# A change to a kernel

A Trainium2 kernel in Tile. Each change is traced through the code before it is run; then its result is given, and at the end why.

## The reference

~~~python
import jax, jax.numpy as jnp
from jax import lax
import numpy as np
D_MODEL = 1024
BATCH = 1
SEQ = 1024
DEPTH = 1
CHUNK = 64
HEAD_SIZE = 64
D_RWKV = D_MODEL
N_RWKV_HEADS = D_RWKV // HEAD_SIZE
D_CONV = D_MODEL
CONV_WIDTH = 31
D_DECAY_LORA = 64
D_AAA_LORA = 64
D_GATE_LORA = 128
D_FF = 4 * D_MODEL
N_BRANCHES = 2
RMS_EPS = 1e-6
LN_EPS = 1e-5
GN_EPS = 64e-5
DECAY_OFFSET = 0.5
COL_RKV = 3 * D_RWKV
COL_GLU = 2 * D_CONV
COL_GATE = N_BRANCHES * D_MODEL
IN_COLS = COL_RKV + COL_GLU + COL_GATE
kernel_name = "hybrid_rwkv7_conformer_gated_block"
def _rmsnorm(x, g):
    xf = x.astype(jnp.float32)
    y = xf * lax.rsqrt(jnp.mean(xf * xf, axis=-1, keepdims=True) + RMS_EPS)
    return (y * g.astype(jnp.float32)).astype(x.dtype)
def _layernorm(x, g, b):
    xf = x.astype(jnp.float32)
    mu = jnp.mean(xf, axis=-1, keepdims=True)
    var = jnp.mean(jnp.square(xf - mu), axis=-1, keepdims=True)
    y = (xf - mu) * lax.rsqrt(var + LN_EPS)
    return (y * g.astype(jnp.float32) + b.astype(jnp.float32)).astype(x.dtype)
def _token_shift(z):
    return jnp.pad(z, ((0, 0), (1, 0), (0, 0)))[:, :-1]
def _heads(z):
    b, t, _ = z.shape
    return z.reshape(b, t, N_RWKV_HEADS, HEAD_SIZE)
def _wkv7_scan(r, w, k, v, kk, a):
    b, t, h, n = r.shape
    n_chunks = t // CHUNK
    def to_chunks(z):
        return jnp.moveaxis(z.astype(jnp.float32).reshape(b, n_chunks, CHUNK, h, n), (1, 2), (0, 1))
    def frame_step(S, inp):
        r_t, w_t, k_t, v_t, kk_t, a_t = inp
        sa = jnp.einsum('bhvk,bhk->bhv', S, -kk_t)
        S = (S * w_t[:, :, None, :]
             + sa[..., None] * (kk_t * a_t)[:, :, None, :]
             + v_t[..., None] * k_t[:, :, None, :])
        o_t = jnp.einsum('bhvk,bhk->bhv', S, r_t)
        return S, o_t
    def chunk_step(S, chunk_inp):
        return lax.scan(frame_step, S, chunk_inp)
    S0 = jnp.zeros((b, h, n, n), jnp.float32)
    inputs = (to_chunks(r), to_chunks(w), to_chunks(k), to_chunks(v), to_chunks(kk), to_chunks(a))
    _, o = lax.scan(chunk_step, S0, inputs)
    return jnp.moveaxis(o, (0, 1), (1, 2)).reshape(b, t, h, n)
def _rwkv7_mixer(h, r, k, v, mu_lora, w0, w1, w2, a0, a1, a2, g1, g2, k_k, k_a, r_k, ln_g, ln_b):
    dh = _token_shift(h) - h
    xw = h + dh * mu_lora[0]
    xa = h + dh * mu_lora[1]
    xg = h + dh * mu_lora[2]
    w_log = -jax.nn.softplus(-(w0 + jnp.tanh(xw @ w1) @ w2)) - DECAY_OFFSET
    decay = jnp.exp(-jnp.exp(w_log.astype(jnp.float32)))
    a = jax.nn.sigmoid(a0 + (xa @ a1) @ a2)
    g = jax.nn.sigmoid(xg @ g1) @ g2
    kk = _heads(k * k_k).astype(jnp.float32)
    kk = kk / jnp.maximum(jnp.linalg.norm(kk, axis=-1, keepdims=True), 1e-12)
    k = k * (1.0 + (a - 1.0) * k_a)
    rh, kh, vh, ah = _heads(r), _heads(k), _heads(v), _heads(a)
    o = _wkv7_scan(rh, _heads(decay), kh, vh, kk, ah)
    mu = jnp.mean(o, axis=-1, keepdims=True)
    var = jnp.mean(jnp.square(o - mu), axis=-1, keepdims=True)
    o = ((o - mu) * lax.rsqrt(var + GN_EPS)).reshape(h.shape[0], h.shape[1], D_RWKV)
    o = (o * ln_g.astype(jnp.float32) + ln_b.astype(jnp.float32)).astype(h.dtype)
    bonus = jnp.sum(rh * kh * r_k, axis=-1, keepdims=True) * vh
    o = o + bonus.reshape(o.shape)
    return o * g
def _conformer_conv_mixer(glu_in, conv_w, conv_b, ln_g, ln_b):
    u = glu_in[..., :D_CONV] * jax.nn.sigmoid(glu_in[..., D_CONV:])
    u = lax.conv_general_dilated(
        u, conv_w[:, None, :], window_strides=(1,), padding=((CONV_WIDTH - 1, 0),),
        dimension_numbers=('NWC', 'WIO', 'NWC'), feature_group_count=D_CONV) + conv_b
    u = _layernorm(u, ln_g, ln_b)
    return jax.nn.silu(u)
def setup_inputs(seed: int = 0) -> dict:
    key = jax.random.key(seed)
    ks = iter(jax.random.split(key, 40))
    L = DEPTH
    f32 = jnp.float32
    def nrm(shape, scale):
        return jax.random.normal(next(ks), shape, f32) * scale
    def unif(shape, lo, hi):
        return jax.random.uniform(next(ks), shape, f32, minval=lo, maxval=hi)
    return {
        "x": nrm((BATCH, SEQ, D_MODEL), 1.0),
        "norm_mix_g": 1.0 + nrm((L, D_MODEL), 0.05),
        "w_in": nrm((L, D_MODEL, IN_COLS), D_MODEL ** -0.5),
        "b_gate": nrm((L, COL_GATE), 0.1),
        "mu_rkv": unif((L, COL_RKV), 0.0, 1.0),
        "mu_lora": unif((L, 3, D_MODEL), 0.0, 1.0),
        "decay_w0": unif((L, D_RWKV), -3.0, 2.0),
        "decay_w1": nrm((L, D_MODEL, D_DECAY_LORA), D_MODEL ** -0.5),
        "decay_w2": nrm((L, D_DECAY_LORA, D_RWKV), 0.1),
        "aaa_a0": nrm((L, D_RWKV), 0.1),
        "aaa_a1": nrm((L, D_MODEL, D_AAA_LORA), D_MODEL ** -0.5),
        "aaa_a2": nrm((L, D_AAA_LORA, D_RWKV), 0.5 * D_AAA_LORA ** -0.5),
        "gate_g1": nrm((L, D_MODEL, D_GATE_LORA), D_MODEL ** -0.5),
        "gate_g2": nrm((L, D_GATE_LORA, D_RWKV), D_GATE_LORA ** -0.5),
        "k_k": 0.85 + nrm((L, D_RWKV), 0.05),
        "k_a": 1.0 + nrm((L, D_RWKV), 0.05),
        "r_k": nrm((L, N_RWKV_HEADS, HEAD_SIZE), 0.1),
        "ln_x_g": 1.0 + nrm((L, D_RWKV), 0.05),
        "ln_x_b": nrm((L, D_RWKV), 0.02),
        "w_rwkv_proj": nrm((L, D_RWKV, D_MODEL), D_RWKV ** -0.5),
        "conv_w": nrm((L, CONV_WIDTH, D_CONV), CONV_WIDTH ** -0.5),
        "conv_b": nrm((L, D_CONV), 0.02),
        "conv_ln_g": 1.0 + nrm((L, D_CONV), 0.05),
        "conv_ln_b": nrm((L, D_CONV), 0.02),
        "w_conv_proj": nrm((L, D_CONV, D_MODEL), D_CONV ** -0.5),
        "w_out": nrm((L, D_MODEL, D_MODEL), D_MODEL ** -0.5),
        "norm_ff_g": 1.0 + nrm((L, D_MODEL), 0.05),
        "w_ff1": nrm((L, D_MODEL, D_FF), D_MODEL ** -0.5),
        "w_ff2": nrm((L, D_FF, D_MODEL), 0.5 * D_FF ** -0.5),
        "norm_final_g": 1.0 + nrm((D_MODEL,), 0.05),
    }
def reference(x, norm_mix_g, w_in, b_gate, mu_rkv, mu_lora, decay_w0, decay_w1, decay_w2,
              aaa_a0, aaa_a1, aaa_a2, gate_g1, gate_g2, k_k, k_a, r_k, ln_x_g, ln_x_b,
              w_rwkv_proj, conv_w, conv_b, conv_ln_g, conv_ln_b, w_conv_proj, w_out,
              norm_ff_g, w_ff1, w_ff2, norm_final_g):
    b, t, _ = x.shape
    for l in range(DEPTH):
        h = _rmsnorm(x, norm_mix_g[l])
        proj = h @ w_in[l]
        rkv = proj[..., :COL_RKV]
        glu_in = proj[..., COL_RKV:COL_RKV + COL_GLU]
        gate_logits = proj[..., COL_RKV + COL_GLU:] + b_gate[l]
        rkv = rkv + (_token_shift(rkv) - rkv) * mu_rkv[l]
        r = rkv[..., :D_RWKV]
        k = rkv[..., D_RWKV:2 * D_RWKV]
        v = rkv[..., 2 * D_RWKV:]
        a_out = _rwkv7_mixer(h, r, k, v, mu_lora[l], decay_w0[l], decay_w1[l], decay_w2[l],
                             aaa_a0[l], aaa_a1[l], aaa_a2[l], gate_g1[l], gate_g2[l],
                             k_k[l], k_a[l], r_k[l], ln_x_g[l], ln_x_b[l])
        c_out = _conformer_conv_mixer(glu_in, conv_w[l], conv_b[l], conv_ln_g[l], conv_ln_b[l])
        gates = jax.nn.sigmoid(gate_logits).reshape(b, t, N_BRANCHES, D_MODEL)
        merged = gates[:, :, 0] * (a_out @ w_rwkv_proj[l]) + gates[:, :, 1] * (c_out @ w_conv_proj[l])
        x = x + merged @ w_out[l]
        h2 = _rmsnorm(x, norm_ff_g[l])
        x = x + jnp.square(jax.nn.relu(h2 @ w_ff1[l])) @ w_ff2[l]
    return _rmsnorm(x, norm_final_g)
_drawn_inputs = setup_inputs
def setup_inputs(seed=0):
    import zlib
    import numpy as np
    out = dict(_drawn_inputs(seed))
    spreads = {}
    factors = {'b_gate': 3.61,
     'aaa_a0': 4.065,
     'k_k': 46.693,
     'k_a': 3.643,
     'ln_x_g': 4.235,
     'ln_x_b': 8.0,
     'conv_b': 4.549,
     'conv_ln_g': 3.055,
     'conv_ln_b': 8.0,
     'norm_ff_g': 3.24}
    for name, (base, spread) in spreads.items():
        noise = np.random.default_rng([zlib.crc32(name.encode()), seed]).standard_normal(out[name].shape)
        drawn = base * np.exp(spread * noise) if base else spread * noise
        out[name] = __import__('jax').numpy.asarray(drawn.astype(out[name].dtype))
    for name, factor in factors.items():
        out[name] = (out[name] * factor).astype(out[name].dtype)
    return out
~~~

## The kernel

This version passes the check below. Parts that the changes do not touch are left out, as marked.

~~~python
import math
from contextlib import ExitStack
import numpy as np
import concourse.bass as bass
import concourse.tile as tile
from concourse import mybir
from concourse._compat import with_exitstack
F32 = mybir.dt.float32
F32R = mybir.dt.float32r
AF = mybir.ActivationFunctionType
ALU = mybir.AluOpType
PSUM = bass.MemoryType.PSUM
DRAM = bass.MemoryType.DRAM
P = 128
T = 1024
NK = 8
SEG = 512
NSEG = 2
NCH = 8
CW = 31
TICK = 1800.0
GAP = 2000.0
DSHARE = 0.95
NT = 24
W_LB = 2
W_XZ = 2
N_SUB = 2
TRACE = True
KAPPA = math.exp(-0.5)
LN2 = math.log(2.0)
RMS_EPS = 1e-6
LN_EPS = 1e-5
GN_EPS = 64e-5
VEC_NAMES = [
# ... lines 35 to 37 left out
VOFF = {n: 8 * i for i, n in enumerate(VEC_NAMES)}
NVEC = 8 * len(VEC_NAMES)
C_GM = 0
C_SM = C_GM + 128
C_M16 = C_SM + SEG
C_ID = C_M16 + 64
C_ON = C_ID + 128
NCONST = C_ON + 128
C_BO = NCONST
# ... lines 47 to 61 left out
def tile_hybrid_block(ctx: ExitStack, tc: tile.TileContext, xT, win, wap, wcp, wop, wf1, wf2,
# ... lines 63 to 65 left out
    class Ordered:
        def __init__(self, engine, price, on):
            self.engine = engine
            self.price = price
            self.on = on
            self.last = None
            self.work = 0.0
        def __getattr__(self, name):
            f = getattr(self.engine, name)
            def issue(*a, **k):
                ins = f(*a, **k)
                self.work += self.price(*a, **k)
                if self.on:
                    if self.last is not None:
                        tc.add_manual_dep(ins.ins, self.last.name, mybir.DependencyInfo(
                            mybir.DependencyClass.NoSync, mybir.DependencyReason.DATA), reason="order")
                    self.last = ins.ins
                else:
                    self.last = None
                return ins
            return issue
    def width(ap):
        return math.prod(ap.shape[1:])
    def mm_price(o, l, r, **k):
        n = width(r) / 2.4
        if r.dtype == F32:
            n *= 2 if l.shape[0] <= 64 and width(l) <= 64 else 4
        return n
    def ew_price(*a, **k):
        return 60 + width(k["out"] if "out" in k else a[0]) / 0.96
# ... lines 96 to 99 left out
    cp = ctx.enter_context(tc.tile_pool(name="cp", bufs=1))
    big = ctx.enter_context(tc.tile_pool(name="big", bufs=2))
    wp = ctx.enter_context(tc.tile_pool(name="wp", bufs=2))
    gp = ctx.enter_context(tc.tile_pool(name="gp", bufs=3, space=PSUM))
    lp = ctx.enter_context(tc.tile_pool(name="lp", bufs=1, space=PSUM))
    mp = ctx.enter_context(tc.tile_pool(name="mp", bufs=2, space=PSUM))
    chp = ctx.enter_context(tc.tile_pool(name="chp", bufs=1, space=PSUM))
    op = ctx.enter_context(tc.tile_pool(name="op", bufs=1, space=PSUM))
    dr = ctx.enter_context(tc.tile_pool(name="dr", bufs=1, space=DRAM))
    def dtile(name, shape):
        return dr.tile(shape, F32, tag=name, name=name)
# ... lines 111 to 119 left out
    NSCR = 2
# ... lines 121 to 123 left out
    cst = cp.tile([P, NCONST], F32, tag="cst", name="cst")
    vt = cp.tile([P, NVEC], F32, tag="vt", name="vt")
    cw = cp.tile([P, NK, CW], F32, tag="cw", name="cw")
    nps = ExitStack()
    np_ = nps.enter_context(tc.tile_pool(name="np", bufs=1))
    xt = np_.tile([P, NK, T], F32, tag="xt", name="xt")
# ... lines 130 to 132 left out
    bones = np_.tile([P, P], F32, tag="bones", name="bones")
# ... lines 134 to 143 left out
    bias = cp.tile([P, 2], F32, tag="bias", name="bias")
    pool.memset(bias[:, 0:1], GN_EPS)
    pool.memset(bias[:, 1:2], math.log(256.0))
    bonr = cp.tile([P, P], F32R, tag="bonr", name="bonr")
    act.activation(bonr, bones, AF.Copy)
    def v(n, i):
        return vt[:, VOFF[n] + i : VOFF[n] + i + 1]
    drv = {}
    def derive(name, src, n, s1, s2):
        t = cp.tile([P, n], F32, tag=name, name=name)
        dve.tensor_scalar(out=t, in0=vt[:, VOFF[src] : VOFF[src] + n], scalar1=s1, scalar2=s2,
                          op0=ALU.mult, op1=ALU.add)
        drv[name] = t
# ... lines 157 to 167 left out
    cws = cp.tile([P, NK, 16], F32, tag="cws", name="cws")
# ... lines 169 to 171 left out
    def dv(n, i):
        return drv[n][:, i : i + 1]
    def gev(name):
        return wp.tile([P, SEG], F32, tag="gev", name=name)
    nload = [0]
    def load_weight(src):
        raw = wp.tile([P, 4, P], F32, tag="raw", name="raw")
        sync.dma_start(raw, src)
        def halve():
            hi = wp.tile([P, 4, P], F32R, tag="whi", name="whi")
            lo = wp.tile([P, 4, P], F32R, tag="wlo", name="wlo")
            act.activation(hi, raw, AF.Copy)
            eng = pool if nload[0] % 2 else dve
            nload[0] += 1
            eng.tensor_tensor(out=lo, in0=raw, in1=hi.bitcast(F32), op=ALU.subtract)
            return hi, lo
        return halve
    def split(hi, lo, src, eng=None):
        act.activation(hi, src, AF.Copy)
        (eng or dve).tensor_tensor(out=lo, in0=src, in1=hi.bitcast(F32), op=ALU.subtract)
    WAIT = "wait"
    def stream(pick):
        after = []
        def halves():
            while True:
                u = pick()
                if u is None:
                    return
                if u is WAIT:
                    yield WAIT, None, None
                elif callable(u):
                    yield u, None, None
                else:
                    for kh in range(2):
                        yield u, kh, load_weight(u[0][:, 4 * kh : 4 * kh + 4, :])
        def follow():
            todo = after[:]
            after.clear()
            for f in todo:
                g = f()
                if g is not None:
                    after.append(g)
        ahead = halves()
        q = []
        def fetch():
            while len(q) < 2 and not (q and q[-1][0] is WAIT):
                e = next(ahead, None)
                if e is None:
                    return
                q.append(list(e) + [None])
        def halve_next():
            if q and q[0][1] is not None and q[0][3] is None:
                q[0][3] = q[0][2]()
        fetch()
        while True:
# ... lines 227 to 244 left out
            if kh == 0:
                ps = {s: gp.tile([P, SEG], F32, tag="g", name="g") for s in segs}
# ... lines 247 to 263 left out
    def run(units):
        todo = list(units)
        for _ in stream(lambda: todo.pop(0) if todo else None):
            pass
    def gemm(wsrc, rhs, evac, segs=(0, 1)):
        run([(wsrc, rhs, evac, segs)])
    def wview(w, m):
        return w[m].rearrange("p (k c) -> p k c", c=P)
    def rms_scale(acc, eps):
        ps = lp.tile([P, SEG], F32, tag="l", name="l")
        pe.matmul(ps, ones, acc, start=True, stop=True)
        rs = acc
        dve.tensor_scalar(out=rs, in0=ps, scalar1=eps, scalar2=None, op0=ALU.add)
        act.activation(rs, rs, AF.Ln)
        act.activation(rs, rs, AF.Exp, scale=-0.5)
        return rs
    TP = T + 2
    hhi = big.tile([P, NK, TP], F32R, tag="big", name="hhi")
    hlo = big.tile([P, NK, TP], F32R, tag="big", name="hlo")
    with nps:
        zc = np_.tile([P, NK, 2], F32, tag="zc", name="zc")
        zd = np_.tile([P, 520], F32, tag="zd", name="zd")
# ... lines 286 to 289 left out
        for s in range(NSEG):
            sl = slice(s * SEG, (s + 1) * SEG)
            acc = np_.tile([P, SEG], F32, tag="acc", name="acc", bufs=2)
            for kt in range(NK):
                sq = np_.tile([P, SEG], F32, tag="sq", name="sq", bufs=3)
# ... lines 295 to 300 left out
            for kt in range(NK):
                h = np_.tile([P, SEG], F32, tag="h", name="h", bufs=3)
# ... lines 303 to 308 left out
    def hrhs(kt, s):
        a = 1 + s * SEG
        return hhi[:, kt, a : a + SEG], hlo[:, kt, a : a + SEG]
    H0, H1 = slice(0, 64), slice(64, 128)
    with ExitStack() as st:
        sp = st.enter_context(tc.tile_pool(name="sp", bufs=1))
        tp = st.enter_context(tc.tile_pool(name="tp", bufs=5))
        rp = st.enter_context(tc.tile_pool(name="rp", bufs=3))
        qp = st.enter_context(tc.tile_pool(name="qp", bufs=4))
        def t2k(name):
            return tp.tile([P, SEG], F32, tag="t2k", name=name)
        def lps():
            return lp.tile([P, SEG], F32, tag="l", name="l")
        def ch(ap):
            return ap.rearrange("p (c t) -> p c t", t=64)
        def lora1(wsrc, mus, ncols, evac):
            ps = [gp.tile([P, SEG], F32, tag="g", name="g") for _ in range(NSEG)]
            for kh in range(2):
                raw = wp.tile([P, 4, P], F32, tag="raw", name="raw")
                sync.dma_start(raw, wsrc[:, 4 * kh : 4 * kh + 4, :])
                for cur in (True, False):
# ... lines 330 to 337 left out
                    whi = wp.tile([P, 4, P], F32R, tag="whi", name="whi")
                    wlo = wp.tile([P, 4, P], F32R, tag="wlo", name="wlo")
# ... lines 340 to 353 left out
        def zt(tag, name, dt=F32R):
            return [qp.tile([P, SEG], dt, tag=tag, name=f"{name}{i}") for i in range(NSEG)]
        def decay_and_a():
# ... lines 357 to 359 left out
            for tgt, src, hi, lo in ((sw, w2a2[0:64], H0, H1), (sa, w2a2[64:128], H1, H0)):
                for i in range(NSEG):
                    cs = slice(i * SEG, (i + 1) * SEG)
                    raw = qp.tile([P, SEG], F32, tag="pl", name="zraw")
                    sync.dma_start(raw[H0], src[:, cs])
                    sync.dma_start(raw[H1], src[:, cs])
                    full = qp.tile([P, SEG], F32R, tag="mr", name="zfull")
                    act.activation(full[lo], raw[lo], AF.Copy)
                    act.activation(tgt[i][hi], raw[hi], AF.Copy)
                    dve.tensor_tensor(out=tgt[i][lo], in0=raw[lo], in1=full.bitcast(F32)[lo], op=ALU.subtract)
            def ev(s, ps):
                act.activation(xw[s][H0], ps[H0], AF.Tanh)
                act.activation(xw[s][H1], ps[H1], AF.Copy)
                for r1, own, other in ((r1w, H0, H1), (r1a, H1, H0)):
                    act.activation(r1[s][own], xw[s][own], AF.Copy)
                    act.activation(r1[s][other], xw[s][own], AF.Copy)
                    dve.tensor_tensor(out=r2[s][own], in0=xw[s][own], in1=r1[s].bitcast(F32)[own],
                                      op=ALU.subtract)
            yield from lora1(wa1, [(0, 0), (1, 64)], 64, ev)
            ZA.append((sw, sa, r1w, r1a, r2))
        ZA = []
        def second_layer(_):
            sw, sa, r1w, r1a, r2 = ZA[0]
            for p in range(NK):
                i, cs = p // 4, slice((p % 4) * P, (p % 4 + 1) * P)
                for s in range(NSEG):
                    sl = slice(s * SEG, (s + 1) * SEG)
                    pss = []
                    for wt_, r1, own in ((sw, r1w, H0), (sa, r1a, H1)):
                        ps = mp.tile([P, SEG], F32, tag="m", name="za")
                        pe.matmul(ps, wt_[i][:, cs], r1[s], start=True, stop=False)
                        pe.matmul(ps, wt_[i][own, cs], r2[s][own], start=False, stop=True)
                        pss.append(ps)
                    yield
                    for ps, nm, dst in zip(pss, ("hw0", "ha0"), (z_d, al_d)):
                        t = qp.tile([P, SEG], F32, tag="pr", name="za")
                        act.activation(t, ps, AF.Tanh, bias=dv(nm, p), scale=0.5)
                        if dst is z_d:
                            dve.tensor_scalar(out=t, in0=t, scalar1=0.5, scalar2=0.5, op0=ALU.mult, op1=ALU.add)
                        sync.dma_start(dst[p][:, sl], t)
        def gate_lora():
            def ev(s, ps):
                t = gev("xg")
                act.activation(t, ps, AF.Tanh, scale=0.5)
                dve.tensor_scalar(out=t, in0=t, scalar1=0.5, scalar2=0.5, op0=ALU.mult, op1=ALU.add)
                sync.dma_start(tg_d[:, s * SEG : (s + 1) * SEG], t)
            yield from lora1(g1, [(2, 0)], 128, ev)
        RKV = {}
        def u_rkv(p, which):
            base = "rkv".index(which)
            last = sp.tile([P, 1], F32, tag="last", name="last", bufs=2)
            def evac(s, ps):
                sh = sp.tile([P, SEG + 1], F32, tag="sh", name="sh")
                if s == 0:
                    dve.memset(sh[:, 0:1], 0.0)
                else:
                    dve.tensor_copy(sh[:, 0:1], last)
                act.activation(sh[:, 1 : SEG + 1], ps, AF.Copy, scale=v("mur", 8 * base + p))
                def rest():
                    t = rp.tile([P, SEG], F32, tag=which, name=which)
                    dve.scalar_tensor_tensor(out=t, in0=ps, scalar=dv("omu", 8 * base + p),
                                             in1=sh[:, 0:SEG], op0=ALU.mult, op1=ALU.add)
                    if s == 0:
                        dve.tensor_copy(last, sh[:, SEG : SEG + 1])
                    RKV[which, NSEG * p + s] = t
                return lambda: rest
            return (wview(win, 8 * base + p), hrhs, evac, (0, 1))
        D = {}
        def parts(src):
            hi = sp.tile([P, SEG], F32R, tag="hsh", name="hsh")
            act.activation(hi, src, AF.Copy)
            lo = sp.tile([P, SEG], F32R, tag="hsl", name="hsl")
            return src, hi, lo
        def parts_lo(src, hi, lo):
            pool.tensor_tensor(out=lo, in0=src, in1=hi.bitcast(F32), op=ALU.subtract)
        def headsum(src, hi, lo):
            ps = lps()
            pe.matmul(ps, bonr, hi, start=True, stop=False)
            pe.matmul(ps, bonr, lo, start=False, stop=True)
            return ps
        def prep(i):
# ... lines 441 to 443 left out
            E = D[i] = {"q": [{}, {}]}
# ... lines 445 to 450 left out
            yield
            hs = parts(sq)
            wt = sp.tile([P, NCH, 65], F32, tag="wt", name="wt")
            pool.memset(wt[:, :, 0:1], 1.0)
            yield
            parts_lo(*hs)
            cum = t2k("cum")
            dve.tensor_tensor_scan(out=cum, data0=scanmask, data1=sg, initial=0.0,
                                   op0=ALU.mult, op1=ALU.add)
            yield
            act.activation(wt[:, :, 1:65], ch(cum), AF.Exp, scale=-KAPPA)
            yield
            ps = headsum(*hs)
            iw = cum
            act.activation(iw, cum, AF.Exp, scale=KAPPA)
# ... lines 466 to 468 left out
            wc = E["wc"] = sp.tile([P, NCH, 1], F32, tag="wc", name="wc", bufs=3)
            pool.tensor_copy(wc, wt[:, :, 64:65])
            yield
            act.activation(rn, rn, AF.Ln)
            yield
            act.activation(rn, rn, AF.Exp, scale=-0.5, bias=bias[:, 1:2])
            yield
            kk = rn
            dve.scalar_tensor_tensor(out=kk, in0=k, scalar=v("kk", p), in1=rn, op0=ALU.mult, op1=ALU.mult)
            kka = sg
# ... lines 479 to 482 left out
            bk = E["bk"] = sp.tile([P, NCH, 2, 64], F32, tag="bk", name="bk")
# ... lines 484 to 492 left out
            yield
            hs = parts(rkk)
            dve.tensor_tensor(out=bk[:, :, 1, :], in0=ch(k2), in1=ch(iw), op=ALU.mult)
            def probe(q):
                qs = slice(4 * q, 4 * q + 4)
                pr = E["q"][q]["pr"] = qp.tile([P, 4, 2, 64], F32, tag="pr", name="pr")
                dve.tensor_tensor(out=pr[:, :, 0, :], in0=ch(kk)[:, qs, :], in1=wt[:, qs, 0:64], op=ALU.mult)
                dve.tensor_tensor(out=pr[:, :, 1, :], in0=ch(r)[:, qs, :], in1=wt[:, qs, 1:65], op=ALU.mult)
            E["probe"] = probe
            yield
            parts_lo(*hs)
            probe(0)
            yield
            yield
            ps = headsum(*hs)
            yield
            need("v", i)
# ... lines 510 to 513 left out
        def v_tm(i):
            vv = RKV["v", i]
            pv = mp.tile([P, 4, P], F32, tag="m", name="pv")
# ... lines 517 to 520 left out
            for q in range(2):
                sav = qp.tile([P, 4, P], F32, tag="sav", name="sav")
                stv = qp.tile([P, 2, 4, 64], F32, tag="stv", name="stv")
                for par in range(2):
                    src = pv[64 * par : 64 * par + 64, 2 * q : 2 * q + 2, :]
                    act.activation(sav[64:128, par:4:2, :], src, AF.Copy)
                    act.activation(stv[64:128, 0, par:4:2, :], src[:, :, 0:64], AF.Copy)
                    act.activation(stv[0:64, 1, par:4:2, :], src[:, :, 64:128], AF.Copy)
                    if par == 0:
                        yield
                D[i]["q"][q].update(sav=sav, stv=stv)
                if i % NSEG == 0 and q == 0:
                    pool.memset(stv[0:64, 0, 0, :], 0.0)
                    pool.memset(stv[64:128, 1, 0, :], 0.0)
                yield
        def front(i, q):
            E = D[i]
# ... lines 538 to 541 left out
            pt = mp.tile([P, 4, P], F32, tag="m", name="pt")
# ... lines 543 to 546 left out
            bkt = Q["bkt"] = qp.tile([P, 4, P], F32, tag="bkt", name="bkt")
            act.activation(bkt, pt, AF.Copy)
            pl = Q["pl"] = qp.tile([P, 2, 4, 64], F32, tag="pl", name="pl")
            act.activation(pl[0:64, 0], pr[0:64, :, 0, :], AF.Copy)
            act.activation(pl[64:128, 1], pr[64:128, :, 0, :], AF.Copy)
            if q == 0:
                E["lt"] = sp.tile([P, NCH, 64], F32, tag="lt", name="lt", bufs=2)
# ... lines 554 to 556 left out
            mr = Q["mr"] = qp.tile([P, 2, 4, 64], F32, tag="mr", name="mr")
            qs = slice(4 * q, 4 * q + 4)
            def mk(a, rows):
                return gm[rows, a : a + 1, :].to_broadcast([rows.stop - rows.start, 4, 64])
            for h in range(2):
                rows = slice(64 * h, 64 * h + 64)
                pg = mp.tile([P, 4, P], F32, tag="m", name="pg")
# ... lines 564 to 570 left out
                dve.tensor_tensor(out=mr[:, h], in0=pg[:, :, 64:128], in1=mk(1, slice(0, 128)), op=ALU.mult)
        def front0(i):
            yield from front(i, 0)
        def front1(i):
            yield from front(i, 1)
        def invert(i):
            E = D[i]
            lt = E["lt"]
            sl_, sx, sz = scr_l[i % NSCR], scr_x[i % NSCR], scr_z[i % NSCR]
            def mat(d, h):
                return d.rearrange("(c h r) -> h c r", h=2, r=4160)[h][:, 0:4096].rearrange(
                    "c (s t) -> s c t", t=64)
            def blk(d):
                return d.rearrange("(q r) -> q r", r=1040)[:, 0:1024].rearrange(
                    "q (s t) -> q s t", t=64)[:, :, 0:16]
            xb = sp.tile([64, 16, 16], F32, tag="xb", name="xb")
# ... lines 587 to 589 left out
            lm = sp.tile([P, NCH, 64], F32, tag="lm", name="lm")
            yield
            dve.tensor_tensor(out=lm, in0=lt, in1=m16.unsqueeze(1).to_broadcast([P, NCH, 64]), op=ALU.mult)
            lb = sp.tile([64, 16, 16], F32, tag="lb", name="lb")
# ... lines 594 to 596 left out
            tmp = sp.tile([64, 16, 16], F32, tag="tmpb", name="tmpb")
            for j in range(15):
# ... lines 599 to 601 left out
                pool.tensor_tensor(out=tmp[:, 0:nr, 0:ncol], in0=lcol, in1=xrow, op=ALU.mult)
                pool.tensor_tensor(out=xb[:, j + 1 : 16, 0:ncol], in0=xb[:, j + 1 : 16, 0:ncol],
                                   in1=tmp[:, 0:nr, 0:ncol], op=ALU.add)
                if j % N_SUB == N_SUB - 1:
                    yield
            zb = lb
            pool.tensor_copy(zb, xb.rearrange("q a b -> q b a"))
            sync.dma_start(blk(sx), xb)
            yield
            sync.dma_start(blk(sz), zb)
            xz = sp.tile([P, 2, NCH, 64], F32, tag="xz", name="xz")
# ... lines 613 to 621 left out
            t1 = lm
            act.activation(t1, ps, AF.Copy)
            yield
            px = mp.tile([P, NCH, 32], F32, tag="m", name="px")
# ... lines 626 to 632 left out
            z2 = E["z"] = sp.tile([P, NCH, 64], F32, tag="z2", name="z2", bufs=2)
            dve.tensor_tensor(out=z2, in0=z0, in1=pz, op=ALU.add)
            yield
            pt = mp.tile([P, NCH, 32], F32, tag="m", name="pt2")
# ... lines 637 to 640 left out
            for b in BOTS:
                act.activation(t2[b], pt[b], AF.Copy)
            yield
            pz2 = mp.tile([P, NCH, 32], F32, tag="m", name="pz2")
# ... lines 645 to 647 left out
            for r in TOPS:
                act.activation(z2[r, :, 32:64], pz2[r], AF.Copy)
        TOPS = [slice(64 * h, 64 * h + 32) for h in range(2)]
        BOTS = [slice(64 * h + 32, 64 * h + 64) for h in range(2)]
        def mm64(lhs, rhs):
            ps = mp.tile([P, NCH, 64], F32, tag="m", name="pi")
            for c in range(NCH):
                for h in range(2):
                    rows = slice(64 * h, 64 * h + 64)
                    pe.matmul(ps[rows, c, :], lhs[rows, c, :], rhs[rows, c, :], start=True, stop=True)
            return ps
        def chain(i):
            p, s = divmod(i, NSEG)
            E = D[i]
            z, wc = E["z"], E["wc"]
            hr = [H0, H1]
            po = op.tile([P, NCH, 64], F32, tag="o", name="po")
            for c in range(NCH):
                q, j = divmod(c, 4)
                Q = E["q"][q]
                pc = chp.tile([P, 3, 64], F32, tag="c", name="pc")
                ps1, ps2, ps3 = pc[:, 0], pc[:, 1], pc[:, 2]
                for h in range(2):
                    pe.matmul(ps1[hr[h]], Q["pl"][:, h, j, :], Q["stv"][:, h, j, :], start=True, stop=True)
                rs = sp.tile([P, 64], F32, tag="rsb", name="rsb", bufs=2)
                act.activation(rs, ps1, AF.Copy)
                for h in range(2):
                    pe.matmul(po[hr[h], c, :], Q["stv"][hr[h], h, j, :], Q["pr"][hr[h], j, 1, :],
                              start=True, stop=False)
                last = s == NSEG - 1 and c == NCH - 1
                if not last:
                    stw = sp.tile([P, 64], F32, tag="stw", name="stw", bufs=2)
                    for h in range(2):
                        act.activation(stw[hr[h]], Q["stv"][hr[h], h, j, :], AF.Copy,
                                       scale=wc[hr[h], c, 0:1])
                yield
                for h in range(2):
                    pe.matmul(ps2[hr[h]], z[hr[h], c, :], rs[hr[h]], start=True, stop=True)
                dve.tensor_copy(Q["sav"][0:64, j, 0:64], ps2[0:64])
                act.activation(Q["sav"][0:64, j, 64:128], ps2[64:128], AF.Copy)
                yield
                if not last:
                    for h in range(2):
                        pe.matmul(ps3[hr[h]], Q["bkt"][:, j, 64 * h : 64 * h + 64],
                                  Q["sav"][:, j, 64 * h : 64 * h + 64], start=True, stop=True)
                    if c < NCH - 1:
                        nq, nj = divmod(c + 1, 4)
# ... lines 695 to 701 left out
                for h in range(2):
                    pe.matmul(po[hr[h], c, :], Q["sav"][:, j, 64 * h : 64 * h + 64], Q["mr"][:, h, j, :],
                              start=False, stop=True)
                if c == NCH - 1:
                    o = E["o"] = sp.tile([P, SEG], F32, tag="gno", name="o")
                    act.activation(o, po.rearrange("p c t -> p (c t)"), AF.Copy)
                yield
        def group_norm(i):
            p, s = divmod(i, NSEG)
            sl = slice(s * SEG, (s + 1) * SEG)
            o = D[i]["o"]
            hs = parts(o)
            yield
            parts_lo(*hs)
            yield
            ps = headsum(*hs)
            yield
            dve.scalar_tensor_tensor(out=o, in0=ps, scalar=-1.0 / 64, in1=o, op0=ALU.mult, op1=ALU.add)
            yield
            sq = sp.tile([P, SEG], F32, tag="gns", name="gsq")
            act.activation(sq, o, AF.Square)
            yield
            hs = parts(sq)
            yield
            parts_lo(*hs)
            yield
            ps = headsum(*hs)
            yield
            act.activation(sq, ps, AF.Ln, scale=1.0 / 64, bias=bias[:, 0:1])
            yield
            act.activation(sq, sq, AF.Exp, scale=-0.5)
            yield
            yield
            dve.tensor_tensor(out=o, in0=o, in1=sq, op=ALU.mult)
            yield
            bn = sp.tile([P, SEG], F32, tag="gns", name="gnb")
# ... lines 738 to 745 left out
        def glu_units(p):
            U = {}
            def ev_b(s, ps):
                U[s] = gev("thb")
                act.activation(U[s], ps, AF.Tanh, scale=0.5)
            def ev_a(s, ps):
                if s == 0:
                    while convs:
                        conv_ops(1, dve.work + TICK)
                    U["u"] = sp.tile([P, 2, 16 + SEG], F32, tag="u", name="u")
                    pool.memset(U["u"][:, :, 0:16], 0.0)
                a = 16 + s * SEG // 2
                dve.scalar_tensor_tensor(
# ... lines 759 to 764 left out
        def conv(p, u):
            x0, x1 = u[:, 0], u[:, 1]
            def tap(x, a, start=0):
                return x[:, 16 - a : 16 - a + SEG]
            fa = sp.tile([P, SEG], F32, tag="fa", name="fa")
            fb = sp.tile([P, 1 + SEG], F32, tag="fb", name="fb")
            xs = sp.tile([P, 16 + SEG], F32, tag="xs", name="xs")
            pool.memset(fb[:, 0:1], 0.0)
            act.activation(fa, tap(x0, 0), AF.Copy, scale=cw[:, p, 30:31])
            act.activation(fb[:, 1:], tap(x1, 0), AF.Copy, scale=cw[:, p, 29:30])
            yield
            dve.tensor_tensor(out=xs, in0=x0, in1=x1, op=ALU.add)
# ... lines 777 to 793 left out
            for a in range(16):
                dve.scalar_tensor_tensor(out=ye[:, 1] if a == 15 else fa, in0=tap(xs, a),
                                         scalar=cws[:, p, 15 - a : 16 - a], in1=fa,
                                         op0=ALU.mult, op1=ALU.subtract if a == 0 else ALU.add)
                yield
            sync.dma_start(c_d[p], y)
        def gate_unit(n):
            m, gi = n % NK, n // NK
            gd = (ga_d, gc_d)[gi]
            def evac(s, ps):
                t = gev("gt")
                act.activation(t, ps, AF.Tanh, scale=0.5, bias=dv("hbg", 8 * gi + m))
                sync.dma_start(gd[m][:, s * SEG : (s + 1) * SEG], t)
            return (wview(win, 40 + n), hrhs, evac, (0, 1))
        done = set()
        def passed(*names):
            return lambda: all(i < 0 or (n, i) in done for n, i in names)
        todo = [(passed(), [u_rkv(0, "k"), decay_and_a, u_rkv(0, "r"), u_rkv(0, "v"), gate_lora])]
        for p in range(NK):
            if p:
                i = NSEG * p + NSEG - 1 - 3
                todo += [(passed((n, i)), [u_rkv(p, n)]) for n in "krv"]
        todo += [(lambda p=p: p == 0 or ("conv", p - 1) in done, glu_units(p)) for p in range(NK)]
        todo += [(passed(), [gate_unit(n)]) for n in range(2 * NK)]
        now = []
        def pick():
            if not now:
                n = next((j for j, (ready, _) in enumerate(todo) if ready()), None)
                if n is None:
                    return WAIT if todo else None
                now.extend(todo.pop(n)[1])
            return now.pop(0)
        G = stream(pick)
        def large(until):
            while pe.work < until:
                e = next(G, None)
                if not e:
                    return e is not None
            return True
        def need(which, i):
            while (which, i) not in RKV:
                if TRACE: print("need", which, i)
                if not next(G):
                    raise RuntimeError((which, i))
        def conv_ops(n, until):
            while convs and n > 0 and dve.work < until:
                n -= 1
                if next(convs[0], "end") == "end":
                    convs.pop(0)
        NI = NK * NSEG
        PLAN = [(2, 2, prep), (24, 0, group_norm), (15, 2, front0), (24, 2, front1), (34, 2, v_tm), (28, 2, invert)]
        PLAN = [(t % NT, d - t // NT, n, f) for n, (t, d, f) in enumerate(PLAN)]
        while not ZA:
            next(G)
        for e in (dve, act, pool):
            e.on = True
        pe0 = pe.work
        behind = 0
        n = 0
        for i in range(-2, NI + 1):
            if i == -2:
                live = [(len(PLAN), second_layer(0))]
            for t in range(NT):
                if i == NI and t > 20:
                    continue
                n += 1
                d0 = dve.work
                if t == 0 and 0 <= i < NI:
                    live.append((-1, chain(i)))
                live += [(rank, f(i + d)) for t0, d, rank, f in PLAN if t0 == t and 0 <= i + d < NI]
                live.sort(key=lambda g: g[0])
                live = [g for g in live if next(g[1], "end") != "end"]
                if TRACE and pe.work > pe0 + n * TICK: print("tick over", i, t, pe.work - pe0 - n * TICK)
                large(pe0 + n * TICK)
                if i == NI:
                    behind = 0
                conv_ops(2, d0 + TICK * DSHARE - behind)
                behind = max(0, behind + dve.work - d0 - TICK)
            if TRACE: print("step", i, len(todo), len(convs), pe.work-pe0-n*TICK)
        while convs or any(len(u) == 2 for _, u in todo):
            large(pe.work + TICK)
            conv_ops(2, dve.work + TICK)
        for e in (dve, act, pool):
            e.on = False
    lt_ = ctx.enter_context(tc.tile_pool(name="late", bufs=1))
    wk = ctx.enter_context(tc.tile_pool(name="wk", bufs=4))
    def wkt(name):
        return wk.tile([P, SEG], F32, tag="wk", name=name)
    def acts(name):
        return [(lt_.tile([P, T], F32R, tag="act", name=f"{name}h{i}", bufs=16),
                 lt_.tile([P, T], F32R, tag="act", name=f"{name}l{i}", bufs=16)) for i in range(NK)]
    def arhs(tiles):
        def f(kt, s):
            h, l = tiles[kt]
            return h[:, s * SEG : (s + 1) * SEG], l[:, s * SEG : (s + 1) * SEG]
        return f
    tas = ExitStack()
    ta_ = tas.enter_context(tc.tile_pool(name="ta", bufs=1))
    g2t = ta_.tile([P, T], F32, tag="g2t", name="g2t")
    sync.dma_start(g2t, g2)
    tg = ta_.tile([P, T], F32, tag="tg", name="tg")
    sync.dma_start(tg, tg_d)
    A = acts("a")
    for kt in range(NK):
        for s in range(NSEG):
            sl = slice(s * SEG, (s + 1) * SEG)
            large(pe.work + GAP)
            y3 = wkt("y3")
            sync.dma_start(y3, a_d[kt][:, sl])
            ps = lp.tile([P, SEG], F32, tag="l", name="l")
            pe.matmul(ps, g2t[:, kt * P : (kt + 1) * P], tg[:, sl], start=True, stop=True)
            dve.scalar_tensor_tensor(out=y3, in0=y3, scalar=v("lxb", kt), in1=ps, op0=ALU.add, op1=ALU.mult)
            split(A[kt][0][:, sl], A[kt][1][:, sl], y3, pool if kt % 2 else dve)
    while large(pe.work + 1):
        pass
    mean = [None, None]
    crs = [None, None]
    def conv_mean(s):
        sl = slice(s * SEG, (s + 1) * SEG)
        acc = lt_.tile([P, SEG], F32, tag="cmean", name="cmean", bufs=2)
# ... lines 914 to 921 left out
        ps = lp.tile([P, SEG], F32, tag="l", name="l")
        pe.matmul(ps, ones, acc, start=True, stop=True)
        act.activation(acc, ps, AF.Copy)
        mean[s] = acc
        yield
    def conv_var(s):
        sl = slice(s * SEG, (s + 1) * SEG)
        acc = lt_.tile([P, SEG], F32, tag="cvar", name="cvar", bufs=2)
# ... lines 930 to 941 left out
    chi = big.tile([P, NK, TP], F32R, tag="big", name="chi")
    clo = big.tile([P, NK, TP], F32R, tag="big", name="clo")
    def ev_pa(m):
        def f(s, ps):
            sl = slice(s * SEG, (s + 1) * SEG)
            g = wkt("ga")
            sync.dma_start(g, ga_d[m][:, sl])
            dve.scalar_tensor_tensor(out=g, in0=g, scalar=1.0, in1=ps, op0=ALU.add, op1=ALU.mult)
            sync.dma_start(y_d[m][:, sl], g)
        return f
    def conv_act(kt, s):
        sl = slice(s * SEG, (s + 1) * SEG)
        c = wkt("cn")
        sync.dma_start(c, c_d[kt][:, sl])
        dve.tensor_tensor(out=c, in0=c, in1=mean[s], op=ALU.subtract)
        dve.tensor_tensor(out=c, in0=c, in1=crs[s], op=ALU.mult)
        th = wkt("cth")
        act.activation(th, c, AF.Tanh, scale=dv("hclg", kt), bias=dv("hclb", kt))
        act.activation(c, c, AF.Identity, scale=v("clg", kt), bias=v("clb", kt))
        dve.scalar_tensor_tensor(out=c, in0=th, scalar=1.0, in1=c, op0=ALU.add, op1=ALU.mult)
        split(chi[:, kt, sl], clo[:, kt, sl], c, pool)
    def conv_branch():
        for f in (conv_mean, conv_var):
            for _ in zip(f(0), f(1)):
                yield
        for kt in range(NK):
            for s in range(NSEG):
                conv_act(kt, s)
            if kt % 2:
                yield
# ... lines 972 to 975 left out
    for _ in background:
        pass
    Y = acts("y")
    def ev_pc(m):
        def f(s, ps):
            sl = slice(s * SEG, (s + 1) * SEG)
            g = wkt("gc")
            sync.dma_start(g, gc_d[m][:, sl])
            ya = wkt("ya")
            sync.dma_start(ya, y_d[m][:, sl])
            dve.scalar_tensor_tensor(out=g, in0=g, scalar=1.0, in1=ps, op0=ALU.add, op1=ALU.mult)
            dve.scalar_tensor_tensor(out=g, in0=g, scalar=0.5, in1=ya, op0=ALU.mult, op1=ALU.add)
            split(Y[m][0][:, sl], Y[m][1][:, sl], g)
        return f
    def crhs(kt, s):
        return chi[:, kt, s * SEG : (s + 1) * SEG], clo[:, kt, s * SEG : (s + 1) * SEG]
# ... lines 992 to 994 left out
    xp = ctx.enter_context(tc.tile_pool(name="xp", bufs=1))
    x1 = [xp.tile([P, T], F32, tag=f"x1_{m}", name=f"x1_{m}") for m in range(NK)]
    nacc = [lt_.tile([P, SEG], F32, tag="cvar", name=f"nacc{s}", bufs=2) for s in range(NSEG)]
    def add_square(s, m, acc, src):
        if m == 0:
            act.activation(acc, src, AF.Square)
        else:
            t = wkt("sq")
            act.activation(t, src, AF.Square)
            dve.tensor_tensor(out=acc, in0=acc, in1=t, op=ALU.add)
    def ev_x1(m):
        def f(s, ps):
            sl = slice(s * SEG, (s + 1) * SEG)
            t = wkt("xr")
            sync.dma_start(t, xT[m * P : (m + 1) * P, sl])
            dve.scalar_tensor_tensor(out=x1[m][:, sl], in0=ps, scalar=0.5, in1=t, op0=ALU.mult, op1=ALU.add)
            add_square(s, m, nacc[s], x1[m][:, sl])
        return f
    h2h = big.tile([P, NK, TP], F32R, tag="big", name="h2h")
    h2l = big.tile([P, NK, TP], F32R, tag="big", name="h2l")
# ... lines 1015 to 1017 left out
        rs = rms_scale(nacc[s], RMS_EPS)
# ... lines 1019 to 1024 left out
    def h2rhs(kt, s):
        return h2h[:, kt, s * SEG : (s + 1) * SEG], h2l[:, kt, s * SEG : (s + 1) * SEG]
    NG = 4
    for g in range(NG):
        Fh = acts(f"f{g}_")
        def ev_f(i):
            def f(s, ps):
                sl = slice(s * SEG, (s + 1) * SEG)
                t = wkt("fr")
                act.activation(t, ps, AF.Relu)
                act.activation(t, t, AF.Square)
                split(Fh[i][0][:, sl], Fh[i][1][:, sl], t)
            return f
# ... lines 1038 to 1040 left out
        fa = [lt_.tile([P, SEG], F32, tag="cmean", name=f"fa{s}", bufs=2) for s in range(NSEG)] if lastg else None
        def ev_2(m):
            def f(s, ps):
                sl = slice(s * SEG, (s + 1) * SEG)
                dve.tensor_tensor(out=x1[m][:, sl], in0=x1[m][:, sl], in1=ps, op=ALU.add)
                if lastg:
                    add_square(s, m, fa[s], x1[m][:, sl])
            return f
# ... lines 1049 to 1067 left out
    def wl(w):
        k, m = w.shape
        return c(w.reshape(k // 1024, 8, P, m // P, P).transpose(0, 3, 2, 1, 4)).reshape(-1, P, 1024)
    def cols(a):
        return np.asarray(a).reshape(-1, P).T
    def kw(w):
        return w.reshape(8, P, w.shape[1]).transpose(1, 0, 2)
    def a(z):
        return np.asarray(z)
# ... lines 1077 to 1092 left out
def kernel(**inputs):
    import concourse.bacc as bacc
    from concourse.bass_utils import run_bass_kernel_spmd
    arrays = host_arrays(**inputs)
    nc = bacc.Bacc("TRN2", target_bir_lowering=False, num_devices=1)
    args = [nc.dram_tensor(n, z.shape, mybir.dt.from_np(z.dtype), kind="ExternalInput").ap()
            for n, z in arrays.items()]
    args.append(nc.dram_tensor("outT", (1024, 1024), F32, kind="ExternalOutput").ap())
    with tile.TileContext(nc) as tc:
        tile_hybrid_block(tc, *args)
    r = run_bass_kernel_spmd(nc, [arrays], core_ids=[0])
    return np.ascontiguousarray(r.results[0]["outT"].T).reshape(1, 1024, 1024)
~~~

## The check

Each version is built for the chip and then run in the instruction-level simulator with its race detector on. The run must end, and the outputs must be finite and agree with the reference within bounds. A version can fail by a data race, a semaphore race, a deadlock, NaN or inf, wrong values, a read of memory that it has not written, or a refusal by the build. The simulator fills memory that was never written with NaN and refuses most reads of bytes that still belong to an earlier tile. Tile gives a tile its slot at its first write; tiles of one tag take their slots in the order in which the code first writes them, while other ready work may be reordered; a deadlock over slots is found when the kernel is built.

## Change 1, to the kernel above

~~~diff
--- before.py
+++ after.py
@@ -18,7 +18,7 @@
 NSEG = 2
 NCH = 8
 CW = 31
-TICK = 1800.0
+TICK = 1850.0
 GAP = 2000.0
 DSHARE = 0.95
 NT = 24
@@ -430,8 +430,8 @@
             act.activation(hi, src, AF.Copy)
             lo = sp.tile([P, SEG], F32R, tag="hsl", name="hsl")
             return src, hi, lo
-        def parts_lo(src, hi, lo):
-            pool.tensor_tensor(out=lo, in0=src, in1=hi.bitcast(F32), op=ALU.subtract)
+        def parts_lo(src, hi, lo, eng=None):
+            (eng or dve).tensor_tensor(out=lo, in0=src, in1=hi.bitcast(F32), op=ALU.subtract)
         def headsum(src, hi, lo):
             ps = lps()
             pe.matmul(ps, bonr, hi, start=True, stop=False)
@@ -453,7 +453,7 @@
             wt = sp.tile([P, NCH, 65], F32, tag="wt", name="wt")
             pool.memset(wt[:, :, 0:1], 1.0)
             yield
-            parts_lo(*hs)
+            parts_lo(*hs, pool)
             cum = t2k("cum")
             dve.tensor_tensor_scan(out=cum, data0=scanmask, data1=sg, initial=0.0,
                                    op0=ALU.mult, op1=ALU.add)
@@ -472,6 +472,7 @@
             act.activation(rn, rn, AF.Ln)
             yield
             act.activation(rn, rn, AF.Exp, scale=-0.5, bias=bias[:, 1:2])
+            yield
             yield
             kk = rn
             dve.scalar_tensor_tensor(out=kk, in0=k, scalar=v("kk", p), in1=rn, op0=ALU.mult, op1=ALU.mult)
@@ -670,7 +671,7 @@
                 for h in range(2):
                     pe.matmul(ps1[hr[h]], Q["pl"][:, h, j, :], Q["stv"][:, h, j, :], start=True, stop=True)
                 rs = sp.tile([P, 64], F32, tag="rsb", name="rsb", bufs=2)
-                act.activation(rs, ps1, AF.Copy)
+                dve.tensor_copy(rs, ps1)
                 for h in range(2):
                     pe.matmul(po[hr[h], c, :], Q["stv"][hr[h], h, j, :], Q["pr"][hr[h], j, 1, :],
                               start=True, stop=False)
@@ -684,7 +685,7 @@
                 for h in range(2):
                     pe.matmul(ps2[hr[h]], z[hr[h], c, :], rs[hr[h]], start=True, stop=True)
                 dve.tensor_copy(Q["sav"][0:64, j, 0:64], ps2[0:64])
-                act.activation(Q["sav"][0:64, j, 64:128], ps2[64:128], AF.Copy)
+                dve.tensor_copy(Q["sav"][0:64, j, 64:128], ps2[64:128])
                 yield
                 if not last:
                     for h in range(2):
@@ -720,7 +721,6 @@
             yield
             sq = sp.tile([P, SEG], F32, tag="gns", name="gsq")
             act.activation(sq, o, AF.Square)
-            yield
             hs = parts(sq)
             yield
             parts_lo(*hs)
@@ -729,9 +729,10 @@
             yield
             act.activation(sq, ps, AF.Ln, scale=1.0 / 64, bias=bias[:, 0:1])
             yield
+            yield
             act.activation(sq, sq, AF.Exp, scale=-0.5)
-            yield
-            yield
+            for _ in range(3):
+                yield
             dve.tensor_tensor(out=o, in0=o, in1=sq, op=ALU.mult)
             yield
             bn = sp.tile([P, SEG], F32, tag="gns", name="gnb")
@@ -841,7 +842,7 @@
                 if next(convs[0], "end") == "end":
                     convs.pop(0)
         NI = NK * NSEG
-        PLAN = [(2, 2, prep), (24, 0, group_norm), (15, 2, front0), (24, 2, front1), (34, 2, v_tm), (28, 2, invert)]
+        PLAN = [(1, 2, prep), (24, 0, group_norm), (14, 2, front0), (24, 2, front1), (35, 2, v_tm), (28, 2, invert)]
         PLAN = [(t % NT, d - t // NT, n, f) for n, (t, d, f) in enumerate(PLAN)]
         while not ZA:
             next(G)
~~~

### Trace

1. Hunks in order.
 - `TICK` 1800 to 1850: how much GEMM work `large` pulls per tick.
 - `parts_lo` gains `eng`, default `dve`: touches `hsl`, with `hsh` as input.
 - The first `parts_lo` in `prep` passes `pool`; the second takes the default.
 - `prep` gets one more `yield` before `kk`.
 - `chain`: `rs` (tag `rsb`) is copied from `ps1` by `dve`; `sav[0:64, j, 64:128]` is copied from `ps2[64:128]` by `dve`. Both read the `chp` bank.
 - `group_norm`: one `yield` gone between Square and `parts(sq)`, one added before Exp, and two become three after it. Tags `gns`, `hsh`, `hsl`, `l`.
 - `PLAN`: `prep` 2 to 1, `front0` 15 to 14, `v_tm` 34 to 35.

2. `parts_lo` on `dve`: `hi.bitcast(F32)` and `src` are SBUF tiles from partition 0, and `lo` is SBUF F32R, as `split` already does on `dve`. `parts_lo(*hs, pool)` expands to four arguments and matches the signature. Operands are legal.

3. `dve.tensor_copy(rs, ps1)`: PSUM fp32 [128,64] to SBUF fp32. VectorE may read PSUM. The writers of `ps1` are two matmuls over `hr[0]` and `hr[1]`, so all 128 partitions are written. In `dve.tensor_copy(Q["sav"][0:64, j, 64:128], ps2[64:128])`, 64 partitions go from start 64 to start 0. It has a single input, so the Trainium skill's VectorE clause on two SBUF inputs in different quadrants does not apply. The new accesses share the `pc` bank with TensorE writes to `ps2`; Tile orders same-bank pairs within a tensor, and `z @ rs` needs `rs` anyway. No collision.

4. Can `dve`, held in code order by `Ordered`, stall for ever on `rs`? For chunk c, `ps1` needs `pl` (an earlier tick), `stv` (updated at tick 3c-1 for c>0) and the single `chp` slot, whose previous tile has its printed reads at ticks up to 3c-1. The lines that consume `ps3` are left out (695 to 701). At c=0, c=4 (tick 12) and c=7 (tick 21), nothing printed that feeds `ps1` comes later than the copy. No cycle is visible.

5. `group_norm(i-1)` starts at tick 0. New ticks: parts 0, lo 1, headsum 2, stt 3, Square plus parts 4, lo 5, headsum 6, Ln 7, Exp 9, multiply 12. Old: second parts 5, headsum 7, Ln 8, Exp 9, multiply 11. `bn` takes the one `gns` slot at tick 13, after the multiply reads `sq`. The order holds.

6. `hsh`, `hsl` and `l` each have one slot (`sp` and `lp` are `bufs=1`). Let m be the number of yields hidden in `prep` before line 451. New `prep`: parts 2+m, lo 3+m, headsum 5+m; old: 3+m, 4+m, 6+m. Both `prep` and the second half of `group_norm` moved one tick earlier, so their relative order is as before. Against the first half, with m=0, `prep` writes `hsh` at tick 2 ahead of `group_norm`'s headsum of the same tick (rank 0 before rank 1). Does act then block its own release? The headsum needs `hi` (act tick 0), `lo` (dve tick 1) and `l`; none lies behind the stalled act copy. It clears.

7. `front0` at 14: it reads `pr` from `probe(0)`. Visible yields put `probe(0)` at start+10 = 11 now, and 2+9 = 11 before. Lead shrinks from four ticks to three; `prep` lines 479 to 492 are left out, so hidden yields cannot be counted. On the printed yields the tile exists.

8. `v_tm` now starts at tick 11 of the preceding step. Its printed segments end some four ticks later, and `chain` touches the next `stv` at tick 23. The `pv` bank is held across those ticks and the other `m` slot serves `front0`. Parts of `front` and `invert` are left out; no cycle follows from the printed lines.

9. `prep` at tick 1 in the first step. `for i in range(-2, NI + 1)`: at i=-2, `live = [(len(PLAN), second_layer(0))]`, rank 6. `PLAN` entry `(1, 2, prep)` has rank 0 and d=2, so `prep(0)` is added at t=1.
 - Tick 0: `second_layer` issues the matmuls of p=0, s=0 and stops at its `yield`, which stands before the tanh and before `sync.dma_start(dst[p][:, sl], t)`.
 - Tick 1: `live.sort(key=lambda g: g[0])` puts `prep(0)` first. Its first segment runs, then `second_layer` resumes and stores `z_d[0][:, 0:512]` and `al_d[0][:, 0:512]`.
 - Old version: `prep(0)` at tick 2, one full tick after those stores.

10. Does that first segment load `z_d`? The load lies in lines left out (441 to 443, 445 to 450). What is printed: `dve.tensor_tensor_scan(... data1=sg ...)` two segments later uses `sg`, and neither printed segment between line 451 and the scan fills it. `z_d` holds the sigmoid for the decay, which is what `sg` must carry. So `sg` is filled before the `yield` at line 451. Unless a hidden yield precedes the load, it is traced at tick 1, ahead of the store.

11. Would Tile save it? Tile derives dependencies from traced order. A read traced before the write becomes the earlier access, and the later store waits for it, not the reverse. `z_d` is written nowhere else in the printed code. The load of p=0, s=0 would fetch DRAM bytes never written, NaN in the simulator. A middle trip does not suffer: `prep(1)` loads at i=-1, and `second_layer` finished its last store at tick 16 of i=-2. Only the first trip is hit, on every schedule.

12. `TICK` 1850 changes how many GEMM units and conv operations are drawn; `need` still pulls missing units and `passed` bounds the run ahead. At i=-2 it cannot move the store before the load, since both are placed by tick and rank.

13. Weighing: the engine moves and the `group_norm` timing close. The `prep` shift removes exactly the one tick that separated the first `z_d` store from its load, with rank order against it. The remaining doubt is the unprinted placement of the load inside `prep`. Forecast: the run should stop on a read of the unwritten `z_d` (or `al_d`) scratch; NaN reaching the values ranks second, and a slot deadlock third.

Verdict before the run: it reads memory that it has not written, or goes out of bounds (chance of passing: 20 in 100).

### Result

The version produced NaN or inf.

~~~text
NonfiniteError: z_d0_121 has 65536 nan elements, 100%
~~~

## Trying a fix

Steps 9 to 11 found this fault: `z_d0_121` is `z_d[0]`, and its 65536 NaN elements are 128 rows by 512 columns, the slice of p=0, s=0. Starting `second_layer` one segment earlier restores the lead and keeps `prep` at tick 1.

~~~diff
--- before.py
+++ after.py
@@ -855,4 +855,5 @@
             if i == -2:
                 live = [(len(PLAN), second_layer(0))]
+                next(live[0][1])
             for t in range(NT):
                 if i == NI and t > 20:
~~~

The first matmuls are traced before tick 0, and the p=0, s=0 stores of both `z_d` and `al_d` at tick 0, ahead of `prep(0)` at tick 1. The last stores move from tick 16 to 15, as `front0` moved from 15 to 14, so the sharing of the two `m` slots keeps its old relation. The extra `yield` in `prep` shifts `probe` against the `pr` tiles; a slot deadlock or a later hidden fault remains a small risk. Chance of passing: 87 in 100.

The patched version passed the check.

The pass confirms that tracing the first stores at tick 0 is enough; the patched version was not run on a chip. It cures the fault in the program's own order. Every hunk of the change stays. The first matmuls now come before tick 0, and every later segment of `second_layer` is traced one tick earlier, so the order edges that `Ordered` adds around its `act` and `dve` instructions can change too. The try says that the extra `yield` in `prep` shifts `probe` against the `pr` tiles. On the printed yields it does not: with the start at tick 1 it leaves `probe(0)` at tick 11. It is the patch that moves the `pr` tiles of `second_layer` one tick earlier. The load in `prep` lies in left-out lines, so its place rests on the message and on the pass. The engine moves and the yields were not tested alone.

## Why change 1 failed

The rule that decides is the code's own trace order: Tile takes dependencies from it, so a store traced after a load waits for that load and cannot feed it. Before the change, the tick between the first store and `prep(0)` protected the load. A chip would be harmed too: the load would fetch whatever the DRAM scratch held, and the decay of the first segment would be wrong.

The trace in hindsight. The cause was found. Steps 9 to 11 decided it. The weak part is step 13, "NaN reaching the values ranks second": NaN is what the run reported. Recounted and correct: the `group_norm` ticks of step 5, `probe(0)` at tick 11 in step 7, and the last store at tick 16 in step 11. Step 6 says that `prep` moved one tick earlier; that holds only from its start to the Exp of `rn`, since the added `yield` leaves `parts(rkk)` at tick 10 on the printed yields, as before. It says the same of the second half of `group_norm`, where it holds only from the second `parts` to Ln: Exp stays at tick 9 and the multiply moves from 11 to 12. Step 4 puts the printed reads of the previous `chp` tile at ticks up to 3c-1. The last printed ones, the copies of `ps2`, are at 3c-2; any read of `ps3` at 3c-1 lies in left-out lines. Step 10 inferred the load from left-out lines; the message confirms the `z_d` read. It does not show whether `al_d` was read as early. The patched version keeps the engine moves, `TICK` and `PLAN`, so in the simulator the questions of steps 4, 6, 7 and 8 close.

To carry over. When a change moves the start tick of one generator in a ranked tick plan, replay the first step by hand and check that every DRAM store it depends on is traced before its load, counting the `yield` that holds the store back and the rank order within the tick.
